# A change to a kernel

A Trainium2 kernel in raw Bass. Each change is traced through the code before it is run; then its result is given, and at the end why.

## The inputs

From the reference program:

~~~python
D_MODEL = 1024
BATCH = 1
SEQ = 128
DEPTH = 2
DEC_BATCH = 1
DEC_SEQ = 512
PAST_LEN = 128
GRID_W = 64
POS_BASE = 10000.0
EPS = 1e-6
A_HEADS = 4
A_DK = 128
A_DV = 128
A_DIM = A_HEADS * A_DV
SHORT_CONV = 7
CHUNK = 64
B_CH = D_MODEL // 2
B_CONV = 31
MIX_WIDTH = A_DIM + B_CH
P_AB = 4 * A_DIM + 4 * A_HEADS + 2 * B_CH
C_GROUPS = 8
PEER_HEADS = 8
PEER_KEYS = 128
PEER_N = PEER_KEYS * PEER_KEYS
PEER_DK = 128
PEER_TOPK = 16
PEER_BLOCK = 128
kernel_name = 'hybrid_deltanet_conformer_fnet_peer_diffusion_step'
F32 = jnp.float32
_drawn_inputs = setup_inputs
def setup_inputs(seed: int = 0) -> dict:
    key = jax.random.key(seed)
    ks = jax.random.split(key, 32)
    ne = (DEPTH + 1) // 2
    no = DEPTH // 2
    nrm = lambda i, shape, scale: jax.random.normal(ks[i], shape, F32) * scale
    dt = jnp.exp(jax.random.uniform(ks[12], (ne, 2, A_HEADS), F32, math.log(1e-3), math.log(0.1)))
    return {
        'x_prompt': nrm(0, (BATCH, SEQ, D_MODEL), 1.0),
        'x_sample': nrm(1, (DEC_BATCH, DEC_SEQ, D_MODEL), 1.0),
        'state_delta': nrm(2, (DEC_BATCH, ne, 2, A_HEADS, A_DK, A_DV), 0.1),
        'c': nrm(3, (DEC_BATCH, D_MODEL), 1.0),
        'c_ctx': nrm(4, (D_MODEL,), 1.0),
        'ada_w': nrm(5, (DEPTH, D_MODEL, 6 * D_MODEL), 0.5 * D_MODEL ** -0.5),
        'ada_b': nrm(6, (DEPTH, 6 * D_MODEL), 0.02),
        'norm1_g': 1.0 + nrm(7, (DEPTH, D_MODEL), 0.02),
        'norm2_g': 1.0 + nrm(8, (DEPTH, D_MODEL), 0.02),
        'w_in_ab': nrm(9, (ne, D_MODEL, P_AB), D_MODEL ** -0.5),
        'conv_qkv_w': nrm(10, (ne, SHORT_CONV, 3 * A_DIM), SHORT_CONV ** -0.5),
        'a_log': jnp.log(jax.random.uniform(ks[11], (ne, 2, A_HEADS), F32, 1.0, 16.0)),
        'dt_bias': dt + jnp.log(-jnp.expm1(-dt)),
        'delta_norm_g': 1.0 + nrm(13, (ne, A_DV), 0.02),
        'conf_dw_w': nrm(14, (ne, B_CONV, B_CH), B_CONV ** -0.5),
        'conf_dw_b': nrm(15, (ne, B_CH), 0.02),
        'conf_ln_g': 1.0 + nrm(16, (ne, B_CH), 0.02),
        'conf_ln_b': nrm(17, (ne, B_CH), 0.02),
        'w_out_ab': nrm(18, (ne, MIX_WIDTH, D_MODEL), MIX_WIDTH ** -0.5),
        'w_out_c': nrm(19, (no, D_MODEL, D_MODEL), D_MODEL ** -0.5),
        'peer_wq': nrm(20, (DEPTH, D_MODEL, PEER_HEADS * 2 * PEER_DK), D_MODEL ** -0.5),
        'peer_k1': nrm(21, (DEPTH, PEER_HEADS, PEER_KEYS, PEER_DK), PEER_DK ** -0.5),
        'peer_k2': nrm(22, (DEPTH, PEER_HEADS, PEER_KEYS, PEER_DK), PEER_DK ** -0.5),
        'peer_u': nrm(23, (DEPTH, PEER_N, D_MODEL), D_MODEL ** -0.5),
        'peer_v': nrm(24, (DEPTH, PEER_N, D_MODEL), 0.5),
        'final_norm_g': 1.0 + nrm(25, (D_MODEL,), 0.02),
    }
def setup_inputs(seed=0):
    import zlib
    import numpy as np
    out = dict(_drawn_inputs(seed))
    spreads = {}
    factors = {'state_delta': 5.589,
     'norm2_g': 19.276,
     'delta_norm_g': 75.809,
     'conf_dw_b': 5.543,
     'conf_ln_g': 74.504,
     'conf_ln_b': 75.687,
     'final_norm_g': 23.697}
    for name, (base, spread) in spreads.items():
        noise = np.random.default_rng([zlib.crc32(name.encode()), seed]).standard_normal(out[name].shape)
        drawn = base * np.exp(spread * noise) if base else spread * noise
        out[name] = jnp.asarray(drawn.astype(out[name].dtype))
    for name, factor in factors.items():
        out[name] = (out[name] * factor).astype(out[name].dtype)
    return out
~~~

## The kernel

This version passes the check below. Parts that the changes do not touch are left out, as marked.

~~~python
from contextlib import ExitStack
import numpy as np
import concourse.bass as bass
from concourse import mybir
F32 = mybir.dt.float32
F32R = mybir.dt.float32r
U32 = mybir.dt.uint32
ALU = mybir.AluOpType
ACT = mybir.ActivationFunctionType
AX = mybir.AxisListType
P = 128
D = 1024
NC = D // P
S_CTX, S_DEC = 128, 512
T = S_CTX + S_DEC
TILES = T // P
# ... lines 17 to 21 left out
HEADS = 4
# ... lines 23 to 53 left out
    def wait(self, n=None):
# ... lines 55 to 62 left out
    def wait(self, n=None):
# ... lines 64 to 69 left out
def load_stage(nc, m, d):
    sm = Sems(nc, "load")
    loaded, added = sm("loaded"), sm("added")
    with nc.sbuf_tensor("pos", [P, NC, S_DEC], F32) as pos:
        with nc.Block() as block:
            @block.sync
            def _(sp):
                for dst, src in ((m["xT"], d["xT"]), (m["mats"], d["mats"]), (m["gains"], d["gains"]),
                                 (pos, d["pos"])):
                    sp.dma_start(dst[:], src).then_inc(loaded, 16)
# ... lines 80 to 91 left out
class Modulation:
# ... lines 93 to 117 left out
    def turn(self, pe):
        k = 2 * self.count
        pe.wait_ge(self.rows_ready, 1)
        for b in range(SLAB // P):
            mm = self.nc.tensor.transpose(self.mod_ps[:, b, :], self.rows[0:k, b * P:(b + 1) * P], self.m["mats"][0:k, IDENT, 0:k])
        mm.then_inc(self.turned, 1)
    def finish(self, dve):
# ... lines 125 to 128 left out
        st.link(self.nc.vector.tensor_tensor(
            m["mod"][:, l].rearrange("p a c k -> p (a c) k")[:, cols].rearrange("p (n b) k -> p b n k", b=b),
            self.mod_ps[:].rearrange("p b (n k) -> p b n k", k=2),
            m["adab"][:, l, cols].rearrange("p (n b) -> p b n", b=b).unsqueeze(3).to_broadcast([P, b, self.count, 2]), ALU.add))
        parts = range(self.first * SLAB // D, (self.first + self.count) * SLAB // D)
        for n in range(2):
            if 1 + 3 * n in parts:
                st.link(self.nc.vector.scalar_tensor_tensor(
                    out=m["amul"][:, l, n], in0=m["mod"][:, l, 1 + 3 * n], scalar=1.0,
                    in1=m["gains"][:, 2 * l + n, :].unsqueeze(2).to_broadcast([P, NC, 2]), op0=ALU.add, op1=ALU.mult))
def ada_stage(nc, m, d):
    sm = Sems(nc, "ada")
# ... lines 141 to 172 left out
def norm_stage(nc, m, tag, mul, add, out):
    sm = Sems(nc, tag)
# ... lines 175 to 178 left out
    with nc.sbuf_tensor(tag + "sq", [P, 2, T], F32) as sq, nc.sbuf_tensor(tag + "var", [P, T], F32) as var, \
# ... lines 180 to 182 left out
        with nc.Block() as block:
# ... lines 184 to 199 left out
            def _(dve):
                st = Steps(dve, steps)
                dve.wait_ge(sq_used, NC)
                for (a, b), ps in zip(SEGS, (ssA, ssB)):
                    nc.vector.tensor_scalar(var[:, a:b], ps[:, 0:b - a], 1.0 / D, EPS, ALU.mult, ALU.add).then_inc(var_ready, 1)
                dve.wait_ge(std_ready, 1)
                st.link(nc.vector.reciprocal(var[:], rstd[:]))
                for c in range(NC):
                    st.link(nc.vector.tensor_tensor(xn[:, c % 2, :], xT[:, c, :], var[:], ALU.mult))
                    if c >= 2:
                        dve.wait_ge(h_used, (16 if final else 1) * (c - 1))
                    for k, (a, b) in enumerate(SEGS):
                        nc.vector.tensor_scalar(h[:, c % 2, a:b], xn[:, c % 2, a:b], mul(c, k), add(c, k),
                                                ALU.mult, ALU.add if add(c, k) is not None else ALU.bypass).then_inc(h_ready, 1)
# ... lines 214 to 255 left out
    sm = Sems(nc, tag)
# ... lines 257 to 326 left out
def copy_out(nc, dst, first=0):
    def evacuate(n, j, ps):
        return nc.scalar.copy(halves(dst[:, bass.ds(n + first, 1), :].rearrange("p o t -> p (o t)")), ps[:, :, 0:HALF])
    return evacuate
def add_to_x(nc, m, gate):
    def evacuate(n, j, ps):
        for half, a, b, k in PIECES:
            x = m["xT"][:, bass.ds(n, 1), a:b].rearrange("p o t -> p (o t)")
            g = gate[:, bass.ds(n, 1), k:k + 1].rearrange("p o t -> p (o t)")
            last = nc.vector.scalar_tensor_tensor(out=x, in0=ps[:, half, a - half * HALF:b - half * HALF], scalar=g, in1=x,
                                                  op0=ALU.mult, op1=ALU.add)
# ... lines 338 to 345 left out
def experts_in_stage(nc, m, tag, d, l, hi, lo, q_dram, a_dram, g_dram):
    sm = Sems(nc, tag)
# ... lines 348 to 351 left out
        sm(x) for x in ("keys_full", "q_full", "scored", "s_taken", "steps", "exp_ready", "exp_done", "ready", "turned",
                        "t_taken", "g_stored"))
    USES = TILE_BLOCKS // 2
    REST = P - TILES * TILE_BLOCKS
    with ExitStack() as es:
        sb = lambda n, shape, dt=F32: es.enter_context(nc.sbuf_tensor(tag + n, shape, dt))
# ... lines 358 to 376 left out
        bank = [es.enter_context(nc.psum_tensor(f"{tag}bank{k}", [P, QUAD, P], F32)) for k in range(4)]
        ident, iota = m["mats"][:, IDENT, :], m["mats"][:, IOTA, :]
# ... lines 379 to 382 left out
        def _(sp):
# ... lines 384 to 390 left out
            with sp.Fori(0, TILES) as t:
# ... lines 392 to 397 left out
            for b in range(REST):
                load(TILES, b)
        @block.tensor
        def _(pe):
# ... lines 402 to 414 left out
            with pe.Fori(0, TILES) as t:
                for b in range(TILE_BLOCKS):
# ... lines 417 to 426 left out
                    if b == 12:
                        pe.wait_ge(ready, t + 2)
                        for w, src in enumerate((rows[:, 0, :], rows[:, 1, :], gate[:].rearrange("p h k -> p (h k)"))):
                            mm = nc.tensor.transpose(bank[2][:, w, :], src, ident)
                        mm.then_inc(turned, 1)
            for b in range(REST):
                products(TILES, b)
        @block.scalar
        def _(act):
# ... lines 436 to 449 left out
            with act.Fori(0, TILES) as t:
                for b in range(TILE_BLOCKS):
# ... lines 452 to 464 left out
                    if b == 9:
                        act.wait_ge(exp_ready, t + 1)
                        nc.scalar.activation(ex[:], ex[:], ACT.Exp).then_inc(exp_done, 1)
# ... lines 468 to 477 left out
            for b in range(REST):
                if b + 1 < REST:
                    split_hi(TILES, b + 1)
                take(TILES, b)
            for j in range(2):
                act.wait_ge(stored[j], 16 * (P // 2 + 1))
            act.wait_ge(g_stored, (16 * STORES) * (TILES + 1))
        @block.vector
        def _(dve):
# ... lines 487 to 491 left out
            def one_hots(t, q):
                j, n, t0 = q % 2, q // 2, q * QUAD
                dve.wait_ge(made[j], t * (NQ // 2) + (n + 1))
                v.tensor_tensor(oh1[:, j], iota.unsqueeze(1).to_broadcast([P, QUAD, P]),
                                tops[:, 0, t0:t0 + QUAD].unsqueeze(2).to_broadcast([P, QUAD, P]), ALU.is_equal).then_inc(one1[j], 1)
                for k in range(QUAD):
                    last = v.tensor_scalar(oh2[:, j, k, :], iota, tops[:, 1, t0 + k:t0 + k + 1], tops[:, 2, t0 + k:t0 + k + 1],
                                           ALU.is_equal, ALU.mult)
                last.then_inc(one2[j], 1)
            split_lo(0, 0)
            with dve.Fori(0, TILES) as t:
# ... lines 503 to 521 left out
                def choose(w):
                    st.link(v.tensor_tensor(eq, pickf[:, w, :].unsqueeze(2).to_broadcast([P, P, TOPK]),
                                            iota[:, 0:TOPK].unsqueeze(1).to_broadcast([P, P, TOPK]), ALU.is_equal))
                    eq4 = eq.rearrange("p (h k) a -> p h k a", h=PEER_HEADS)
                    st.link(v.tensor_tensor(eq4, eq4, idxf[:, w:NSC:2, :].unsqueeze(2).to_broadcast([P, PEER_HEADS, TOPK, TOPK]), ALU.mult))
                    if w == 0:
                        dve.wait_ge(turned, t + 1)
                    st.link(v.tensor_reduce(rows[:, w, :], eq, AX.X, ALU.add))
                for b in range(TILE_BLOCKS):
# ... lines 531 to 540 left out
                    if b == 5:
                        st.wait()
                        st.done(v.tensor_copy(idxf[:], idx[:]))
                        v1 = val[:, 0:NSC:2, :].unsqueeze(3).to_broadcast([P, PEER_HEADS, TOPK, TOPK])
                        v2 = val[:, 1:NSC:2, :].unsqueeze(2).to_broadcast([P, PEER_HEADS, TOPK, TOPK])
# ... lines 546 to 549 left out
                    if b == 9:
                        st.wait()
                        v.tensor_tensor(ex[:], sv[:], sv[:, :, 0:1].to_broadcast([P, PEER_HEADS, TOPK]), ALU.subtract).then_inc(exp_ready, 1)
# ... lines 553 to 558 left out
                    if b == 11:
                        dve.wait_ge(exp_done, t + 1)
                        st.link(v.tensor_reduce(den[:], ex[:], AX.X, ALU.add))
                        st.link(v.reciprocal(rden[:], den[:]))
                        v.tensor_tensor(gate[:], ex[:], rden[:].unsqueeze(2).to_broadcast([P, PEER_HEADS, TOPK]), ALU.mult).then_inc(ready, 1)
# ... lines 564 to 566 left out
            for b in range(1, REST):
                split_lo(TILES, b)
    sm.close()
def experts_out_stage(nc, m, tag, v_dram, g_dram, a_dram, gate):
    sm = Sems(nc, tag)
# ... lines 572 to 577 left out
    with ExitStack() as es:
        sb = lambda n, shape, dt=F32: es.enter_context(nc.sbuf_tensor(tag + n, shape, dt))
# ... lines 580 to 589 left out
        def _(sp):
            credit(sp, v_split + w_ready + w_split + evac_done + chunk_done[0] + chunk_done[1])
            with sp.Fori(0, N_IT) as i:
                for s in range(2 * GRP):
# ... lines 594 to 597 left out
                    for k, src in enumerate((g_dram, a_dram)):
                        sp.dma_start(ga[:, r, k], src[bass.ds(i * 2 * GRP + s, 1)].rearrange("o p n -> p (o n)")).then_inc(g_full[r], 16)
# ... lines 600 to 617 left out
        def _(dve):
            def prepare(i, s):
# ... lines 620 to 622 left out
                nc.vector.tensor_tensor(w[:, r, :], ga[:, r, 0, :], ga[:, r, 1, :], ALU.mult).then_inc(w_ready[r], 1)
                dve.wait_ge(w_hi[r], u + 1)
                nc.vector.tensor_tensor(wlo[:, s, :], w[:, r, :], whi[:, s, :].bitcast(F32), ALU.subtract).then_inc(w_split[r], 1)
            def evacuate(i, grp, c):
# ... lines 627 to 629 left out
                for half, a, b, k in PIECES:
                    x = m["xT"][:, c, a:b]
                    last = nc.vector.scalar_tensor_tensor(out=x, in0=psums[j][:, half, a - half * HALF:b - half * HALF],
                                                          scalar=gate[:, c, k:k + 1], in1=x, op0=ALU.mult, op1=ALU.add)
# ... lines 634 to 670 left out
IDENT, IOTA, INCL, NMATS = 0, 1, 2, 4
STRICT, LEVEL = 0, 2
NMASKS = LEVEL + 2 * LEVELS
def constants():
    r, c = np.arange(P)[:, None], np.arange(P)[None, :]
    mats = [r == c, np.broadcast_to(c, (P, P)), r <= c, r >= c, r < c, r > c]
    for level in range(LEVELS):
# ... lines 678 to 680 left out
        mats += [lower, lower.T]
    mats = np.stack(mats, 1).astype(np.float32)
    return np.ascontiguousarray(mats[:, :NMATS]), np.ascontiguousarray(mats[:, NMATS:])
def col_a(t):
    return t if t < S_CTX else t + PAD_A
def decay_stage(nc, m, d, hi, lo, lg, beta, gcol):
    sm = Sems(nc, "decay")
    full, wsplit, rows_made, rows_taken, made, steps, act_steps, summed = (
        sm(x) for x in ("full", "wsplit", "rows_made", "rows_taken", "made", "steps", "act_steps", "summed"))
    K = 4 * HEADS
    with nc.sbuf_tensor("wab", [P, NC, 16], F32) as wab, nc.sbuf_tensor("wabhi", [P, NC, 16], F32R) as wabhi, \
            nc.sbuf_tensor("wablo", [P, NC, 16], F32R) as wablo, nc.sbuf_tensor("alog", [P, 2, 8], F32) as alog, \
            nc.sbuf_tensor("alpha", [P, TILES, 8], F32) as alpha, nc.sbuf_tensor("abuf", [P, 3, TILES, 8], F32) as abuf, \
            nc.sbuf_tensor("abrows", [P, T], F32) as rows, nc.psum_tensor("abT", [P, 2, 512], F32) as abT, \
            nc.psum_tensor("abps", [P, TILES, 16], F32) as abps, nc.psum_tensor("gps", [P, TILES, 8], F32) as gps:
        with nc.Block() as block:
# ... lines 697 to 701 left out
            def _(pe):
# ... lines 703 to 710 left out
                for t in range(TILES):
                    mm = nc.tensor.transpose(abps[:, t, :], rows[0:K, t * P:(t + 1) * P], m["mats"][0:K, IDENT, 0:K])
                mm.then_inc(made, 1)
                pe.wait_ge(steps, 5)
                for dr in range(2):
                    for t in range(TILES):
                        mm = nc.tensor.matmul(gps[:, t, dr * 4:dr * 4 + 4], m["mats"][:, INCL + dr, :], lg[:, t, dr * 4:dr * 4 + 4],
# ... lines 718 to 720 left out
            def _(act):
# ... lines 722 to 728 left out
                st.link(nc.scalar.activation(abuf[:, 0], abuf[:, 0], ACT.Exp, scale=-1.0))
                st.done(nc.scalar.activation(abuf[:, 1], abuf[:, 0], ACT.Ln, bias=1.0))
                st.done(nc.scalar.activation(abuf[:, 2, 0, :], alog[:, 0, :], ACT.Exp))
                st.done(nc.scalar.activation(beta[:], abps[:, :, 8:16], ACT.Sigmoid))
                st.wait()
            @block.vector
            def _(dve):
# ... lines 736 to 739 left out
                st.link(nc.vector.tensor_tensor(alpha[:], abps[:, :, 0:8], alog[:, 1:2, :].to_broadcast([P, TILES, 8]), ALU.add))
# ... lines 741 to 744 left out
                st.link(nc.vector.tensor_tensor(alpha[:], alpha[:], abuf[:, 2, 0:1, :].to_broadcast([P, TILES, 8]), ALU.mult))
                st.link(nc.vector.tensor_scalar(lg[:], alpha[:], -1.0, None, ALU.mult))
# ... lines 747 to 749 left out
class ShortConvolution:
    def __init__(self, nc, sm, d, src, dst, w):
        self.nc, self.d, self.src, self.dst, self.w = nc, d, src, dst, w
# ... lines 753 to 755 left out
    def start(self, dve):
        for a, e in ((0, PAD_A), (PAD_A + S_CTX, 2 * PAD_A + S_CTX), (LEN_A - PAD_A, LEN_A)):
            self.nc.vector.memset(self.src[:, :, a:e], 0.0).then_inc(self.padded, 1)
        dve.wait_ge(self.padded, 3)
        dve.wait_ge(self.full, 16)
    def step(self, dve, i, j):
        v, n = self.nc.vector, LEN_A - TAPS_A + 1
        half = (TAPS_A + 1) // 2
        for tap in range(j * half, min((j + 1) * half, TAPS_A)):
            if tap:
                hold(dve, self.conv, i * (2 * TAPS_A) + 2 * tap)
            for e in range(2):
                b = bass.ds(i * 2 + e, 1)
                flat = lambda ap: ap.rearrange("p o t -> p (o t)")
                x, wt, out = flat(self.src[:, b, tap:tap + n]), flat(self.w[:, b, tap:tap + 1]), flat(self.dst[:, b, :])
                if tap == 0:
                    ins = v.tensor_scalar(out, x, wt, None, ALU.mult)
                else:
                    ins = v.scalar_tensor_tensor(out=out, in0=x, scalar=wt, in1=out, op0=ALU.mult, op1=ALU.add)
# ... lines 775 to 777 left out
def qkv_norm_stage(nc, m, d, dst, z_in, z):
    sm = Sems(nc, "conv")
# ... lines 780 to 782 left out
        sm(x) for x in ("sq_ready", "sq_used", "var_ready", "std_ready", "inv_ready", "normed", "silued"))
    with nc.sbuf_tensor("csq", [P, 2, N], F32) as sq, \
# ... lines 785 to 790 left out
        with nc.Block() as block:
# ... lines 792 to 795 left out
            def _(dve):
                for b in range(2 * HEADS):
# ... lines 798 to 802 left out
                    for (a0, a1), ps in zip(SEGS, psums[j]):
                        nc.vector.tensor_scalar(var[:, j, a0:a1], ps[:, 0:a1 - a0], f, f * EPS, ALU.mult, ALU.add).then_inc(var_ready, 1)
# ... lines 805 to 807 left out
                    for a0, a1 in SEGS:
                        x = dst[:, b, col_a(a0):col_a(a0) + a1 - a0]
                        nc.vector.tensor_tensor(x, x, var[:, j, a0:a1], ALU.mult).then_inc(normed, 1)
# ... lines 811 to 818 left out
            def _(act):
                for b in range(NB):
                    nc.scalar.activation(dst[:, b, :], dst[:, b, :], ACT.Silu).then_inc(silued, 1)
                nc.scalar.activation(z[:], z_in, ACT.Silu).then_inc(silued, 1)
                for b in range(2 * HEADS):
# ... lines 824 to 826 left out
                    nc.scalar.activation(sq[:, b % 2, :], dst[:, b, :], ACT.Square).then_inc(sq_ready, 1)
# ... lines 828 to 845 left out
def conformer_stage(nc, m, d, conf, hi, lo, first):
    sm = Sems(nc, "conf")
# ... lines 848 to 850 left out
        sm(x) for x in ("full", "sig", "conv", "sq_ready", "sq_used", "steps", "act_steps", "sum_done", "centred",
                        "var_done", "scaled", "split"))
    with nc.sbuf_tensor("hh", [P, NB, LEN_B], F32) as hh, nc.sbuf_tensor("acc", [P, NB, N], F32) as acc, \
# ... lines 854 to 860 left out
        with nc.Block() as block:
# ... lines 862 to 900 left out
                                              start=b == 0, stop=b == NB - 1)
                    mm.then_inc(sq_used, 1)
            @block.vector
            def _(dve):
                st = Steps(dve, steps)
                v = nc.vector
                zeros = ((0, PAD_B), (PAD_B + S_CTX, 2 * PAD_B + S_CTX), (LEN_B - PAD_B, LEN_B))
                for a, e in zeros:
                    v.memset(hh[:, :, a:e], 0.0).then_inc(conv, 1)
                v.memset(rstd[:], 1.0).then_inc(conv, 1)
                dve.wait_ge(sig, NB)
                for b in range(NB):
                    for k, (a, e) in enumerate(SEGS):
                        c0 = a + PAD_B * (k + 1)
                        v.tensor_tensor(hh[:, b, c0:c0 + e - a], conf[:, b, a:e], conf[:, NB + b, a:e], ALU.mult).then_inc(conv, 1)
                dve.wait_ge(full, 16)
                base = 4 + 2 * NB
                dve.wait_ge(conv, base)
                for tap in range(TAPS_B):
                    for b in range(NB):
                        x, wt = hh[:, b, tap:tap + N], w[:, b, tap:tap + 1]
                        if tap == 0:
                            ins = v.tensor_scalar(acc[:, b, :], x, wt, w[:, b, TAPS_B:TAPS_B + 1], ALU.mult, ALU.add)
                        else:
                            dve.wait_ge(conv, base + (tap - 1) * NB + b + 1)
                            ins = v.scalar_tensor_tensor(out=acc[:, b, :], in0=x, scalar=wt, in1=acc[:, b, :], op0=ALU.mult, op1=ALU.add)
                        ins.then_inc(conv, 1)
                dve.wait_ge(conv, base + TAPS_B * NB)
                dve.wait_ge(sum_done, 1)
                for c0, a, e in cols:
                    st.done(v.tensor_scalar(mean[:, c0:c0 + e - a], (bA if a == 0 else bB)[:, 0:e - a], 1.0 / B_CH, None, ALU.mult))
                st.done(v.memset(mean[:, S_CTX:S_CTX + PAD_B], 0.0))
                st.wait()
                for b in range(NB):
                    v.tensor_tensor(acc[:, b, :], acc[:, b, :], mean[:], ALU.subtract).then_inc(centred, 1)
                dve.wait_ge(centred, NB)
                dve.wait_ge(sq_used, NB)
                for c0, a, e in cols:
                    v.tensor_scalar(rstd[:, c0:c0 + e - a], (bA if a == 0 else bB)[:, 0:e - a], 1.0 / B_CH, EPS,
                                    ALU.mult, ALU.add).then_inc(var_done, 1)
                dve.wait_ge(act_steps, 1)
                st.link(v.reciprocal(rstd[:], mean[:]))
                for b in range(NB):
                    st.done(v.tensor_tensor(acc[:, b, :], acc[:, b, :], rstd[:], ALU.mult))
                st.wait()
                for b in range(NB):
                    v.tensor_scalar(acc[:, b, :], acc[:, b, :], w[:, b, TAPS_B + 1:TAPS_B + 2], w[:, b, TAPS_B + 2:TAPS_B + 3],
                                    ALU.mult, ALU.add).then_inc(scaled, 1)
                for b in range(NB):
                    dve.wait_ge(split, b + 1)
                    st.done(v.tensor_tensor(lo[:, first + b, :], out[:, b, :], hi[:, first + b, :].bitcast(F32), ALU.subtract))
                st.wait()
                mod.finish(dve)
    sm.close()
def tokens_stage(nc, m, qkv, tok):
    sm = Sems(nc, "tok")
    made, taken = ([sm(f"{x}{j}") for j in range(2)] for x in ("made", "taken"))
    with nc.psum_tensor("tA", [P, HEADS, P], F32) as tA, nc.psum_tensor("tB", [P, HEADS, P], F32) as tB:
        work = [(w, t) for w in range(2) for t in range(TILES)]
        with nc.Block() as block:
            @block.tensor
            def _(pe):
                for n, (w, t) in enumerate(work):
                    if n >= 2:
                        pe.wait_ge(taken[n % 2], n // 2)
                    c0 = col_a(t * P)
                    for h in range(HEADS):
                        mm = nc.tensor.transpose((tA, tB)[n % 2][:, h, :], qkv[:, (w + 1) * HEADS + h, c0:c0 + P], m["mats"][:, IDENT, :])
                    mm.then_inc(made[n % 2], 1)
            @block.scalar
            def _(act):
                for n, (w, t) in enumerate(work):
                    act.wait_ge(made[n % 2], n // 2 + 1)
                    nc.scalar.copy(tok[:, w, t], (tA, tB)[n % 2][:]).then_inc(taken[n % 2], 1)
                for j in range(2):
                    act.wait_ge(taken[j], len(work) // 2)
    sm.close()
def delta_stage(nc, m, d, qkv, tok, lg, beta, gcol, o_acc, state_out):
    sm = Sems(nc, "delta")
    names = ("full", "zeroed", "wide", "gsum", "prod", "diff", "gcopy", "exped", "decayed", "nmat", "ptmat", "scaled",
# ... lines 981 to 987 stand in the diff
        lgb, betab = sb("lgb", [P, DH, P]), sb("betab", [P, DH, P])
# ... lines 989 to 995 stand in the diff
        banks = [es.enter_context(nc.psum_tensor(f"dl_ps{k}", [P, DH, P], F32)) for k in range(4)]
        gbc, bbc, kk, kq = banks
        ident = m["mats"][:, IDENT, :]
        mats = m["mats"]
        block = es.enter_context(nc.Block())
        units = [((t, TILES - t) if t else (0, 0), 1 if t else 0) for t in range(TILES)]
        heads = lambda dr: slice(dr * HEADS, (dr + 1) * HEADS)
        both_dh = lambda dr: range(dr * HEADS, (dr + 1) * HEADS)
        cols = lambda t: slice(col_a(t * P), col_a(t * P) + P)
        def xz_count(n, level, dr):
            return 4 * (n * (LEVELS + 1) + level) + (2 * (dr + 1) if level else 4)
        @block.sync
        def _(sp):
            sp.dma_start(masks[:], d["masks"]).then_inc(masked_in, 16)
            sp.dma_start(states[1][:], d["state"]).then_inc(full, 16)
            sp.wait_ge(s_new, DH)
            sp.dma_start(state_out.rearrange("k d v -> d k v"), states[0][:]).then_inc(st_out, 16)
            sp.wait_ge(st_out, 16)
        @block.tensor
        def _(pe):
            for n, (tiles, k) in enumerate(units):
# ... lines 1017 to 1029 stand in the diff
                    nc.tensor.matmul(kk[:, dh, :], kT, kT, start=True, stop=True)
# ... lines 1031 to 1036 stand in the diff
                        pe.wait_ge(xz, xz_count(n, level, dr))
                        for dh in both_dh(dr):
                            mm = nc.tensor.matmul(gbc[:, dh, :], nm[:, dh, :], Z[:, dh, :], start=True, stop=True)
                        mm.then_inc(qt_mm, 1)
                    for dr in range(2):
                        pe.wait_ge(qt_done, 2 * a + dr + 1)
                        for dh in both_dh(dr):
                            mm = nc.tensor.matmul(bbc[:, dh, :], Qt[:, dh, :], X[:, dh, :], start=True, stop=True)
                            if level < LEVELS - 1:
                                mm = nc.tensor.matmul(kk[:, dh, :], X[:, dh, :], Qt[:, dh, :], start=True, stop=True)
                        mm.then_inc(xz_mm, 1)
                pe.wait_ge(scaled, 8 * (n + 1))
                pe.wait_ge(ptmat, n + 1)
                for dr in range(2):
                    pe.wait_ge(xz, xz_count(n, LEVELS, dr))
                    for dh in both_dh(dr):
                        mm = nc.tensor.matmul(kq[:, dh, :], kb[:, dh, :], X[:, dh, :], start=True, stop=True)
                    mm.then_inc(w_mm, 1)
                if n == 0:
                    pe.wait_ge(zeroed, 1)
                if n == 1:
                    pe.wait_ge(full, 16)
                for dr in range(2):
                    pe.wait_ge(wneg_done, 2 * n + dr + 1)
                    for dh in both_dh(dr):
                        nc.tensor.matmul(gbc[:, dh, :], X[:, dh, :], vb[:, dh, :], start=True, stop=False)
                        mm = nc.tensor.matmul(gbc[:, dh, :], wneg[:, dh, :], S[:, dh, :], start=False, stop=True)
                    mm.then_inc(u_mm, 1)
                for dr in range(2):
                    pe.wait_ge(u_done, 2 * n + dr + 1)
                    for dh in both_dh(dr):
                        nc.tensor.matmul(bbc[:, dh, :], S[:, dh, :], qdec[:, dh, :], start=True, stop=False)
                        mm = nc.tensor.matmul(bbc[:, dh, :], u[:, dh, :], pt[:, dh, :], start=False, stop=True)
                    mm.then_inc(o_mm, 1)
                for dr in range(2):
                    for dh in both_dh(dr):
                        mm = nc.tensor.matmul(kk[:, dh, :], kdec[:, dh, :], u[:, dh, :], start=True, stop=True)
                    mm.then_inc(s_mm, 1)
        @block.scalar
        def _(act):
            for n in range(TILES):
# ... lines 1078 to 1090 stand in the diff
                for dr in range(2):
                    act.wait_ge(u_mm, 2 * n + dr + 1)
                    nc.scalar.copy(u[:, heads(dr), :], gbc[:, heads(dr), :]).then_inc(u_done, 1)
        @block.gpsimd
        def _(pool):
            for n, (tiles, _) in enumerate(units):
                pool.wait_ge(small, n + 1)
                if n:
                    pool.wait_ge(s_mm, 2 * n)
                for dr in range(2):
                    t, hs = tiles[dr], heads(dr)
                    per = lambda x: x.unsqueeze(2).to_broadcast([P, HEADS, P])
                    nc.gpsimd.tensor_tensor(kb[:, hs, :], tok[:, 0, t], per(beg[:, hs]), ALU.mult).then_inc(scaled, 1)
                    nc.gpsimd.tensor_tensor(vb[:, hs, :], tok[:, 1, t], per(beta[:, t, hs]), ALU.mult).then_inc(scaled, 1)
                    nc.gpsimd.tensor_tensor(kdec[:, hs, :], tok[:, 0, t], per(kd[:, hs]), ALU.mult).then_inc(scaled, 1)
                    nc.gpsimd.tensor_tensor(qdec[:, hs, :], qkv[:, 0:HEADS, cols(t)], egbc[:, hs, :], ALU.mult).then_inc(scaled, 1)
# ... lines 1107 to 1124 stand in the diff
                    v.tensor_scalar(dt_[:, dh, :], gbc[:, dh, :], gcol[:, t, dh:dh + 1], 0.0, ALU.subtract, ALU.min).then_inc(diff, 1)
                v.tensor_copy(gl[:, 0:HEADS], gbc[:, 0:HEADS, P - 1]).then_inc(decayed, 1)
                v.tensor_copy(gl[:, HEADS:DH], gbc[:, HEADS:DH, 0]).then_inc(decayed, 1)
                for dr in range(2):
                    v.tensor_copy(eg[:, heads(dr)], gcol[:, tiles[dr], heads(dr)]).then_inc(decayed, 1)
                dve.wait_ge(decayed, 5 * n + 4)
                if n:
# ... lines 1132 to 1153 stand in the diff
                        hs = heads(dr)
                        dve.wait_ge(qt_mm, 2 * a + dr + 1)
                        mask = masks[:, LEVEL + 2 * level + dr, :].unsqueeze(1).to_broadcast([P, HEADS, P])
                        v.tensor_tensor(Qt[:, hs, :], gbc[:, hs, :], mask, ALU.mult).then_inc(qt_done, 1)
                    for dr in range(2):
                        hs = heads(dr)
                        dve.wait_ge(xz_mm, 2 * a + dr + 1)
                        dve.wait_ge(xz, xz_count(n, level, dr))
# ... lines 1162 to 1167 stand in the diff
                        dve.wait_ge(o_add, 1)
                    o = o_acc[:, :, tiles[dr] * P:(tiles[dr] + 1) * P]
                    v.tensor_tensor(o, o, bbc[:, heads(dr), :], ALU.add).then_inc(o_add, 1)
                if n == 1:
                    dve.wait_ge(full, 16)
                for dh in range(DH):
                    dve.wait_ge(s_mm, 2 * n + dh // HEADS + 1)
                    v.scalar_tensor_tensor(out=S[:, dh, :], in0=S[:, dh, :], scalar=egl[:, dh:dh + 1], in1=kk[:, dh, :],
                                           op0=ALU.mult, op1=ALU.add).then_inc(s_new, 1)
                dve.wait_ge(s_new, DH * (n + 1))
                dve.wait_ge(o_add, 2 * (n + 1))
    sm.close()
def gated_norm_stage(nc, m, o_acc, z, hi, lo):
    sm = Sems(nc, "onorm")
    sq_ready, made, var_ready, std_ready, steps, out_ready, hi_ready, root_used = (
        sm(x) for x in ("sq_ready", "made", "var_ready", "std_ready", "steps", "out_ready", "hi_ready", "root_used"))
    with nc.sbuf_tensor("osq", [P, HEADS, T], F32) as sq, nc.sbuf_tensor("ovar", [P, HEADS, T], F32) as var, \
            nc.psum_tensor("oA", [P, 512], F32) as oA, nc.psum_tensor("oB", [P, 512], F32) as oB:
        with nc.Block() as block:
            @block.scalar
            def _(act):
                for h in range(HEADS):
                    nc.scalar.activation(sq[:, h, :], o_acc[:, h, :], ACT.Square).then_inc(sq_ready, 1)
                act.wait_ge(var_ready, 2 * HEADS)
                nc.scalar.activation(sq[:], var[:], ACT.Sqrt).then_inc(std_ready, 1)
                for h in range(HEADS):
                    act.wait_ge(out_ready, h + 1)
                    nc.scalar.copy(hi[:, h, :], o_acc[:, h, :]).then_inc(hi_ready, 1)
            @block.tensor
            def _(pe):
                for h in range(HEADS):
                    pe.wait_ge(sq_ready, h + 1)
                    if h:
                        pe.wait_ge(var_ready, 2 * h)
                    for (a, b), ps in zip(SEGS, (oA, oB)):
                        mm = nc.tensor.matmul(ps[:, 0:b - a], m["ones"][:], sq[:, h, a:b], start=True, stop=True)
                    mm.then_inc(made, 1)
            @block.vector
            def _(dve):
                st = Steps(dve, steps)
                v = nc.vector
                for h in range(HEADS):
                    dve.wait_ge(made, h + 1)
                    for (a, b), ps in zip(SEGS, (oA, oB)):
                        v.tensor_scalar(var[:, h, a:b], ps[:, 0:b - a], 1.0 / DK, EPS, ALU.mult, ALU.add).then_inc(var_ready, 1)
                dve.wait_ge(std_ready, 1)
                st.link(v.reciprocal(var[:], sq[:]))
                st.link(v.scalar_tensor_tensor(out=o_acc[:], in0=o_acc[:], scalar=m["gains"][:, NORM_A, 0:1], in1=var[:],
                                               op0=ALU.mult, op1=ALU.mult))
                for h in range(HEADS):
                    v.tensor_tensor(o_acc[:, h, :], o_acc[:, h, :], z[:, h, :], ALU.mult).then_inc(out_ready, 1)
                for h in range(HEADS):
                    dve.wait_ge(hi_ready, h + 1)
                    st.done(v.tensor_tensor(lo[:, h, :], o_acc[:, h, :], hi[:, h, :].bitcast(F32), ALU.subtract))
                st.wait()
    sm.close()
def fourier_stage(nc, m, d, hi, lo, out_hi, out_lo):
    sm = Sems(nc, "dft")
    full, dhi, dlo, one_mm, one_hi, one_lo, two_mm, two_hi, two_lo, two_out = (
        sm(x) for x in ("full", "dhi", "dlo", "one_mm", "one_hi", "one_lo", "two_mm", "two_hi", "two_lo", "two_out"))
    NCHAN, NCTX, NSEQ = 2 * P, 2 * P, 8 * S_DEC
    NALL = NCHAN + NCTX + NSEQ
    with ExitStack() as es:
        sb = lambda n, shape, dt=F32: es.enter_context(nc.sbuf_tensor("ft_" + n, shape, dt))
        dft, dfthi, dftlo = sb("dft", [P, NALL]), sb("dfthi", [P, NALL], F32R), sb("dftlo", [P, NALL], F32R)
        f1, f1hi, f1lo = sb("f1", [P, TILES, NCHAN]), sb("f1hi", [P, TILES, NCHAN], F32R), sb("f1lo", [P, TILES, NCHAN], F32R)
        f2 = sb("f2", [P, T])
        ps1 = [es.enter_context(nc.psum_tensor(f"ft_a{k}", [P, 2, NCHAN], F32)) for k in range(3)]
        psA = es.enter_context(nc.psum_tensor("ft_pa", [P, 128], F32))
        psB = es.enter_context(nc.psum_tensor("ft_pb", [P, 512], F32))
        block = es.enter_context(nc.Block())
        triple = lambda a, al, b, bl: ((a, b), (a, bl), (al, b))
        @block.sync
        def _(sp):
            sp.dma_start(dft[:], d["dft"]).then_inc(full, 16)
        @block.scalar
        def _(act):
            act.wait_ge(full, 16)
            nc.scalar.copy(dfthi[:], dft[:]).then_inc(dhi, 1)
            for g in range(NC):
# ... lines 1248 to 1250 left out
                for t in range(TILES):
# ... lines 1252 to 1274 left out
        def _(pe):
            pe.wait_ge(dlo, 1)
            def channels(g):
                if g:
                    pe.wait_ge(one_hi, 6 * g - 1)
                for t in range(TILES):
# ... lines 1281 to 1285 left out
            for g in range(NC):
# ... lines 1287 to 1289 left out
                for k, ps in enumerate((psA, psB)):
                    tiles = range(1) if k == 0 else range(1, TILES)
                    prods = [(t, part, x, y) for t in tiles for part in range(2) for x, y in triple(f1hi, f1lo, dfthi, dftlo)]
# ... lines 1293 to 1304 left out
def build(nc, d, out, stop=None):
    with ExitStack() as top:
        sb = lambda es, n, shape, dt=F32: es.enter_context(nc.sbuf_tensor(n, shape, dt))
        m = {
            "xT": sb(top, "xT", [P, NC, T]),
            "mats": sb(top, "mats", [P, NMATS, P]),
# ... lines 1311 to 1344 left out
def even_mixer(nc, m, d, hi, lo, state_out):
    with ExitStack() as es:
        sb = lambda e, n, shape, dt=F32: e.enter_context(nc.sbuf_tensor(n, shape, dt))
        qkv = sb(es, "qkv", [P, 3 * HEADS, LEN_A - TAPS_A + 1])
        z = sb(es, "z", [P, HEADS, T])
        lg, beta, gcol = (sb(es, n, [P, TILES, 2 * HEADS]) for n in ("lg", "beta", "gcol"))
        with ExitStack() as inner:
# ... lines 1352 to 1366 left out
            decay_stage(nc, m, d, hi, lo, lg, beta, gcol)
            qkv_norm_stage(nc, m, d, qkv, zc[:, 0:HEADS, :], z)
            conformer_stage(nc, m, d, conf, hi, lo, HEADS)
        with ExitStack() as inner:
            tok = sb(inner, "tok", [P, 2, TILES, HEADS, P])
            o_acc = sb(inner, "o_acc", [P, HEADS, T])
            tokens_stage(nc, m, qkv, tok)
            delta_stage(nc, m, d, qkv, tok, lg, beta, gcol, o_acc, state_out)
# ... lines 1375 to 1406 left out
def layout(x_prompt, x_sample, state_delta, c, c_ctx, ada_w, ada_b, norm1_g, norm2_g, w_in_ab, conv_qkv_w, a_log, dt_bias,
# ... lines 1408 to 1420 left out
    return {
        "xT": chunked(np.concatenate([g(x_prompt)[0], g(x_sample)[0]], 0).T),
        "pos": position_embedding(),
        "mats": constants()[0],
        "masks": constants()[1],
# ... lines 1426 to 1457 left out
~~~

## The check

Each version is built for the chip and then run in the instruction-level simulator with its race detector on. The run must end, and the outputs must be finite and agree with the reference within bounds. A version can fail by a data race, a semaphore race, a deadlock, NaN or inf, wrong values, a read of memory that it has not written, or a refusal by the build. The simulator fills memory that was never written with NaN and refuses most reads of bytes that still belong to an earlier tile. The race detector takes semaphore waits and drains, with what follows from them, as order. Queue order serves between TensorE's matmuls and transposes, except in the row-tile case below; on another engine it does not order a compute instruction's write after an earlier compute instruction's read, whatever the distance. It also counts as data races, when nothing orders them, two engines on one PSUM bank and 32-partition quadrant, reads included; two matmuls from different row tiles of one tiling mode into one bank and quadrant; and two Pool instructions in which different Q7 cores both read or both write the same 16 partitions, the cores being counted from each operand's start partition. A wait on an engine's compute instruction covers its earlier compute instructions. Most reads of SBUF or PSUM bytes last written under another tensor's name are refused, padding included.

## Change 1, to the kernel above

~~~diff
--- before.py
+++ after.py
@@ -981,7 +981,7 @@
              "staged", "qt_mm", "qt", "xz_mm", "xz", "w_mm", "wneg", "u_mm", "u", "o_mm", "o_add", "s_mm", "s_new", "st_out", "small")
     full, zeroed, wide, gsum, prod, diff, gcopy, exped, decayed, nmat, ptmat, scaled, staged, qt_mm, qt_done, xz_mm, xz, w_mm, \
         wneg_done, u_mm, u_done, o_mm, o_add, s_mm, s_new, st_out, small = (sm(x) for x in names)
-    masked_in = sm("masked_in")
+    masked_in, causal = sm("masked_in"), sm("causal")
     DH = 2 * HEADS
     with ExitStack() as es:
         sb = lambda n, shape, dt=F32: es.enter_context(nc.sbuf_tensor("dl_" + n, shape, dt))
@@ -989,7 +989,7 @@
         egbc, dt_, nm, pt = sb("egbc", [P, DH, P]), sb("dt", [P, DH, P]), sb("nm", [P, DH, P]), sb("pt", [P, DH, P])
         X, Z, Qt = sb("X", [P, DH, P]), sb("Z", [P, DH, P]), sb("Qt", [P, DH, P])
         kb, vb, kdec, qdec = sb("kb", [P, DH, P]), sb("vb", [P, DH, P]), sb("kdec", [P, DH, P]), sb("qdec", [P, DH, P])
-        wneg, u = lgb, betab
+        wneg, u = dt_, egbc
         states = (sb("sctx", [P, DH, P]), sb("sdec", [P, DH, P]))
         gl, kd, eg, egl, beg = (sb(n, [P, DH]) for n in ("gl", "kd", "eg", "egl", "beg"))
         masks = sb("masks", [P, NMASKS, P])
@@ -1017,13 +1017,16 @@
                 S = states[k]
                 pe.wait_ge(wide, 4 * (n + 1))
                 if n:
-                    pe.wait_ge(o_add, 2 * n)
-                    pe.wait_ge(s_new, DH * n)
                     pe.wait_ge(u_done, 2 * n)
                 for dh in range(DH):
-                    nc.tensor.matmul(gbc[:, dh, :], lgb[:, dh, :], mats[:, INCL + dh // HEADS, :], start=True, stop=True)
-                    mm = nc.tensor.matmul(bbc[:, dh, :], betab[:, dh, :], ident, start=True, stop=True)
+                    mm = nc.tensor.matmul(gbc[:, dh, :], lgb[:, dh, :], mats[:, INCL + dh // HEADS, :], start=True, stop=True)
                 mm.then_inc(gsum, 1)
+                if n:
+                    pe.wait_ge(o_add, 2 * n)
+                for dh in range(DH):
+                    nc.tensor.matmul(bbc[:, dh, :], betab[:, dh, :], ident, start=True, stop=True)
+                if n:
+                    pe.wait_ge(s_new, DH * n)
                 for dh in range(DH):
                     h, t = dh % HEADS, tiles[dh // HEADS]
                     kT = qkv[:, HEADS + h, cols(t)]
@@ -1031,6 +1034,7 @@
                     mm = nc.tensor.matmul(kq[:, dh, :], kT, qkv[:, h, cols(t)], start=True, stop=True)
                 mm.then_inc(prod, 1)
                 pe.wait_ge(nmat, 4 * (n + 1))
+                pe.wait_ge(exped, 5 * n + 2)
                 for level in range(LEVELS):
                     a = n * LEVELS + level
                     for dr in range(2):
@@ -1078,13 +1082,15 @@
                 act.wait_ge(gsum, n + 1)
                 if n:
                     act.wait_ge(o_mm, 2 * n)
+                act.wait_ge(diff, DH * (n + 1))
+                nc.scalar.activation(dt_[:], dt_[:], ACT.Exp).then_inc(exped, 1)
                 act.wait_ge(decayed, 5 * n + 2)
+                if n:
+                    act.wait_ge(s_mm, 2 * n)
                 nc.scalar.activation(egbc[:], gbc[:], ACT.Exp).then_inc(exped, 1)
                 act.wait_ge(gcopy, 3 * (n + 1))
                 for x in (kd, eg, egl):
                     nc.scalar.activation(x[:], x[:], ACT.Exp).then_inc(exped, 1)
-                act.wait_ge(diff, DH * (n + 1))
-                nc.scalar.activation(dt_[:], dt_[:], ACT.Exp).then_inc(exped, 1)
                 for dr in range(2):
                     act.wait_ge(w_mm, 2 * n + dr + 1)
                     nc.scalar.mul(wneg[:, heads(dr), :], kq[:, heads(dr), :], -1.0).then_inc(wneg_done, 1)
@@ -1107,18 +1113,18 @@
         @block.vector
         def _(dve):
             v = nc.vector
+            def widen(tiles):
+                for dr in range(2):
+                    t, hs = tiles[dr], heads(dr)
+                    for dst, src in ((lgb, lg), (betab, beta)):
+                        v.tensor_copy(dst[:, hs, :], src[:, t, hs].unsqueeze(2).to_broadcast([P, HEADS, P])).then_inc(wide, 1)
+            widen(units[0][0])
             v.memset(states[0][:], 0.0).then_inc(zeroed, 1)
             v.memset(o_acc[:], 0.0).then_inc(zeroed, 1)
             dve.wait_ge(zeroed, 2)
             dve.wait_ge(masked_in, 16)
             for n, (tiles, k) in enumerate(units):
                 S = states[k]
-                for dr in range(2):
-                    t, hs = tiles[dr], heads(dr)
-                    for dst, src in ((lgb, lg), (betab, beta)):
-                        v.tensor_copy(dst[:, hs, :], src[:, t, hs].unsqueeze(2).to_broadcast([P, HEADS, P])).then_inc(wide, 1)
-                for x in (X, Z):
-                    v.tensor_copy(x[:], ident.unsqueeze(1).to_broadcast([P, DH, P])).then_inc(xz, 2)
                 dve.wait_ge(gsum, n + 1)
                 for dh in range(DH):
                     t = tiles[dh // HEADS]
@@ -1132,22 +1138,25 @@
                     dve.wait_ge(scaled, 8 * n)
                 v.tensor_tensor(kd[:], gl[:], eg[:], ALU.subtract).then_inc(gcopy, 1)
                 v.tensor_copy(egl[:], gl[:]).then_inc(gcopy, 2)
+                for x in (X, Z):
+                    v.tensor_copy(x[:], ident.unsqueeze(1).to_broadcast([P, DH, P])).then_inc(xz, 2)
+                by_dir = lambda x: x[:].rearrange("p (r h) t -> p r h t", r=2)
+                both = lambda a, mats=masks: mats[:, a:a + 2, :].unsqueeze(2).to_broadcast([P, 2, HEADS, P])
+                dve.wait_ge(prod, n + 1)
+                v.tensor_tensor(by_dir(nm), by_dir(kk), both(STRICT), ALU.mult).then_inc(nmat, 1)
+                dve.wait_ge(nmat, 4 * n + 1)
+                v.tensor_tensor(nm[:], nm[:], bbc[:], ALU.mult).then_inc(nmat, 1)
+                dve.wait_ge(nmat, 4 * n + 2)
+                dve.wait_ge(exped, 5 * n + 1)
+                v.tensor_tensor(nm[:], nm[:], dt_[:], ALU.mult).then_inc(nmat, 2)
                 dve.wait_ge(exped, 5 * (n + 1))
                 for dr in range(2):
                     v.tensor_tensor(beg[:, heads(dr)], eg[:, heads(dr)], beta[:, tiles[dr], heads(dr)], ALU.mult).then_inc(
                         *((small, 1) if dr else (decayed, 1)))
-                masked = dt_[:].rearrange("p (r h) t -> p r h t", r=2)
-                both = lambda a, mats=masks: mats[:, a:a + 2, :].unsqueeze(2).to_broadcast([P, 2, HEADS, P])
-                v.tensor_tensor(masked, masked, both(INCL, m["mats"]), ALU.mult).then_inc(nmat, 1)
-                dve.wait_ge(nmat, 4 * n + 1)
-                dve.wait_ge(prod, n + 1)
+                dve.wait_ge(nmat, 4 * n + 4)
+                v.tensor_tensor(by_dir(dt_), by_dir(dt_), both(INCL, m["mats"]), ALU.mult).then_inc(causal, 1)
+                dve.wait_ge(causal, n + 1)
                 v.tensor_tensor(pt[:], dt_[:], kq[:], ALU.mult).then_inc(ptmat, 1)
-                dve.wait_ge(ptmat, n + 1)
-                v.tensor_tensor(dt_[:], dt_[:], kk[:], ALU.mult).then_inc(nmat, 1)
-                dve.wait_ge(nmat, 4 * n + 2)
-                v.tensor_tensor(masked, masked, both(STRICT), ALU.mult).then_inc(nmat, 1)
-                dve.wait_ge(nmat, 4 * n + 3)
-                v.tensor_tensor(nm[:], dt_[:], bbc[:], ALU.mult).then_inc(nmat, 1)
                 for level in range(LEVELS):
                     a = n * LEVELS + level
                     for dr in range(2):
@@ -1162,6 +1171,8 @@
                         v.tensor_tensor(X[:, hs, :], X[:, hs, :], bbc[:, hs, :], ALU.subtract).then_inc(xz, 1 if level < LEVELS - 1 else 2)
                         if level < LEVELS - 1:
                             v.tensor_tensor(Z[:, hs, :], Z[:, hs, :], kk[:, hs, :], ALU.subtract).then_inc(xz, 1)
+                if n + 1 < TILES:
+                    widen(units[n + 1][0])
                 for dr in range(2):
                     dve.wait_ge(o_mm, 2 * n + dr + 1)
                     if n == 0 and dr:
~~~

### Trace

1. The diff, hunk by hunk.
 - a: adds semaphore `causal`.
 - b: `wneg, u` move from `lgb, betab` to `dt_, egbc`.
 - c (PE): `gsum` now covers only the gbc matmuls. The `o_add` wait moves before the bbc matmuls, and `s_new` before kk/kq.
 - d (PE): adds `pe.wait_ge(exped, 5 * n + 2)` before the levels.
 - e (ACT): the Exp of `dt_` moves first, and egbc's Exp gains a wait on `s_mm`.
 - f, g, h (DVE): `widen` runs before the loop and again after the levels. The X/Z resets move after `gcopy`. `nm` is built as kk·STRICT·bbc·exp(dt), and pt uses `causal`.

2. Space and legality. `causal` is one more semaphore. The aliases add no buffer, and all four tensors are `[P, DH, P]` F32, so shapes and dtypes agree. `by_dir(kk)` reads PSUM with the SBUF masks as the other input, and `nm*bbc` also has one PSUM input. The Trainium skill's PSUM page limits a VectorE instruction to one PSUM tensor input, so both are legal. Each product writes SBUF. The 4-D shape `[P, 2, HEADS, P]` is the one the removed lines used.

3. Banks. Each PSUM tensor has 8·128·4 = 4096 bytes per partition, two banks, one per direction. Four tensors fill eight banks, so gbc, bbc, kk and kq never share one.

4. PE start of unit n. Does the early gbc write meet a reader? The last gbc readers of unit n-1 are the ACT copies `nc.scalar.copy(u..., gbc...)`, which increment `u_done`; PE waits for 2n, all of them. DVE read gbc in the levels through `qt_done`, which PE waited for. DVE in the tail of n-1 reads bbc and kk only. It closes. bbc is then written after `o_add` 2n, which counts both additions of every earlier unit. kk is written after `s_new` 8n. kq was last read by ACT for wneg (`wneg_done` waited) and by DVE for pt (`ptmat` waited). All close.

5. `lgb`/`betab`. Can `widen` for n+1 overwrite inputs PE still reads? It stands after the level loop. DVE has by then waited `gsum` n+1, covering the lgb reads, and `prod` n+1, issued after the bbc matmuls, which covers the betab reads although those matmuls have no increment of their own. The check states that a wait on an engine's compute instruction covers its earlier compute instructions. Counts: the pre-loop call gives `wide` = 4, PE at n=0 wants 4; the call in unit 0 gives 8, PE at n=1 wants 8; unit 3 gives 20 and PE at n=4 wants 20. The guard `if n + 1 < TILES` stops there. No deadlock arises, as widening needs only the levels of unit n.

6. `dt_` as wneg. Unit n's `diff` operations overwrite dt_ after `gsum` n+1. PE issued that after unit n-1's `u_mm` products, which read wneg, and after waiting `wneg_done` for ACT's writes. Thus both the reads and the writes of wneg are covered. In the unit, ACT exponentiates dt_ after `diff` 8(n+1). Its increment makes `exped` 5n+1, which DVE waits for before `nm*dt_`. DVE then waits `nmat` 4n+4 before the in-place causal mask, ordering the write after that read, and `causal` n+1 before pt.

7. Can ACT's wneg write catch pt reading dt_? The write follows `w_mm` 2n+1. PE issued w_mm after `pe.wait_ge(ptmat, n + 1)`, and pt is the last DVE read of dt_. It closes for both directions.

8. `egbc` as u. The old values u are read by `o_mm` and `s_mm` products; the added `act.wait_ge(s_mm, 2 * n)` covers both before the new Exp. In the other direction, u overwrites egbc after Pool's qdec reads. PE waited `scaled` 8(n+1), Pool's complete total through unit n, before w_mm, and ACT waits for a later `u_mm`. Pool's read follows `small` n+1, raised after DVE waited `exped` 5(n+1). It closes.

9. `exped` counts. Unit n gives dt_ 5n+1, egbc 5n+2, kd/eg/egl 5n+3 to 5n+5, all from ACT. Is the new PE wait needed and correct? `nmat` 4(n+1) now implies only 5n+1, so egbc could still be reading gbc. PE's wait for 5n+2 orders level 0's gbc write after that read. ACT's gbc read itself follows `decayed` 5n+2, which covers all eight `diff` reads and both gl copies by DVE, so the two engines do not read a gbc bank together.

10. `nmat` trips. Unit 0: 1, 2, then +2 = 4; the waits are 1, 2, 4. Unit 2 starts at 8: 9, 10, 12. Unit 4 ends at 20. PE wants 4(n+1), met only by the last product. DVE's reads of kk follow `prod` n+1, and PE does not write kk or bbc again until the levels, after `nmat`. PE may begin level 0 in gbc while DVE forms pt from kq; the banks differ.

11. X and Z. The reset now follows `gsum` n+1, and PE's last X reads, in unit n-1's `u_mm`, are earlier on PE. The two resets add 4 to `xz`, and `xz_count(n, 0, dr)` is 4·n·(LEVELS+1)+4. The levels add four each, the last one by two X increments of 2. The counts are unchanged.

12. Small vectors and eg. kd and egl are written after `scaled` 8n and DVE's own final `s_new` wait, so Pool's kd reads and DVE's egl reads are finished. eg was read by `beg`, whose completion Pool awaited through `small`; `scaled` reached PE before `gsum`, so the new eg copy is ordered. ACT exponentiates eg only after `gcopy` 3(n+1), following DVE's raw read for kd.

13. pt and nm reuse. The previous PE reads of nm (levels) and pt (`o_mm`) precede `gsum` n+1 on PE, which DVE waits for. S in unit n is read in `u_mm`, still after `s_new` 8n.

14. Cycles. At n=1, ACT needs `o_mm` 2, `diff` 16, `decayed` 7 and `s_mm` 2. PE's s_mm of unit 0 needs ACT's unit 0 u copies, which are already behind ACT. DVE needs `gsum` 2, which PE gives after `u_done` 2 and `wide` 8, both earlier. DVE's nm needs `prod`, which needs o_add 2 and s_new 8 from DVE's earlier unit. No wait points forward.

15. Values. Old nm was dt·INCL·kk·STRICT·bbc; STRICT lies inside INCL for each direction, as r<c in r<=c and r>c in r>=c. The new product is the same up to rounding. `diff` is clamped at 0 by `ALU.min`, so the Exp is at most 1. pt keeps dt·INCL·kq.

16. Forecast: no fault was found. The riskiest new access is ACT's u copy into egbc while Pool may read it; `pe.wait_ge(scaled, 8 * (n + 1))` before w_mm closes it, and next comes egbc's gbc read against level 0, closed by the added `exped` wait. A pass is expected.

Verdict before the run: it passes the check (chance of passing: 93 in 100).

### Result

The version passed the check.

## Why change 1 passed

A near version failed with a data race:

~~~text
PsumBankConflict: PSUM bank conflict (core 0): PE WRITE(dl_ps0) and the earlier Activation READ(dl_ps0) both use PSUM bank 0, partitions 0-31, and nothing orders them: the earlier instruction is Activation instruction #162 and engine PE is only synchronized with Activation instructions through #161.
Prior Instruction I-3593 : ACT Activation wait:S[delta_decayed]>=2 out=[dt.float32@dl_egbc_set:[[1024, 128], [1, 1024]]] in=[dt.float32@dl_ps0_set:[[1024, 128], [1, 1024]], 0, 1, 0] func=ActivationFunctionType.Exp  update:S[delta_exped]++1
[cut]
~~~

From that version to this one:

~~~diff
--- before.py
+++ after.py
@@ -1035,4 +1035,5 @@
                 mm.then_inc(prod, 1)
                 pe.wait_ge(nmat, 4 * (n + 1))
+                pe.wait_ge(exped, 5 * n + 2)
                 for level in range(LEVELS):
                     a = n * LEVELS + level
~~~

The easiest place to break was level 0's matmul into `gbc`. The change makes `nm` from `kk`, `bbc` and the exponentiated `dt_`, so DVE's last `nmat` increment follows only `dve.wait_ge(exped, 5 * n + 1)`, the `dt_` Exp. ACT now issues that Exp first and then `nc.scalar.activation(egbc[:], gbc[:], ACT.Exp)`, which still reads `gbc`. PE's wait for `nmat` 4(n+1) therefore no longer covers that read. `pe.wait_ge(exped, 5 * n + 2)` does.

The near version lacks exactly that line. Its message shows an ACT Exp from `dl_ps0` to `dl_egbc` waiting for `delta_decayed` >= 2, which is 5n+2 at n = 0. It is Activation instruction #162, and PE is synchronized only through #161, likely the `dt_` Exp. The PE write's own line is cut; it is likely the level 0 `gbc` matmul.

Before the change, the `dt_` Exp came last of the five, and `nmat` followed `dve.wait_ge(exped, 5 * (n + 1))`, so `nmat` alone covered the `gbc` read.

The deciding rule is in the check and the message: two engines on one bank and quadrant must be ordered. The Trainium skill's PSUM page reports such a collision as a hardware error on trn2.

The trace in hindsight. The forecast was right. Step 9 decided it: it saw that `nmat` 4(n+1) now implies only `exped` 5n+1, and that 5n+2 protects the `gbc` read. The near run confirms that the wait is needed. Step 16 ranked this second, behind the `u` copy into `egbc`, which `scaled` 8(n+1) does close.

Recounted: `wide` 4 to 20 over five units, `nmat` 9, 10, 12 in unit 2, `decayed` 7 and `diff` 16 at n = 1, and two banks per tensor all agree with the code. 

The pass settles, for the simulator only, the aliasing of `dt_` and `egbc` and the early `widen`.

To carry over. When a PSUM reader is moved behind the instruction whose count a consumer indirectly waits for, recompute which instructions that wait still covers before another engine rewrites the bank. Add a wait for the moved reader's own count where it no longer does.
